# A change to a kernel

A Trainium2 kernel in Tile for eight cores. Each change is traced through the code before it is run; then its result is given, and at the end why.

## The inputs

From the reference program:

~~~python
D_MODEL = 1024
BATCH = 1
SEQ = 128
DEPTH = 1
DEC_BATCH = 1
DEC_SEQ = 512
PAST_LEN = 128
GRID_W = 64
CONV_DIM = 512
CONV_WIDTH = 31
NA_HEADS = 8
HEAD_DIM = 64
NA_DIM = NA_HEADS * HEAD_DIM
NA_KH = 8
NA_KW = 16
NA_QB = 16
NA_KB = NA_QB + NA_KW
NA_NCB = GRID_W // NA_QB
FNET_GROUPS = 4
FNET_DIM = 512
FNET_GROUP_DIM = FNET_DIM // FNET_GROUPS
N_BRANCHES = 3
IN_DIM = 2 * CONV_DIM + 3 * NA_DIM + FNET_DIM + N_BRANCHES * D_MODEL
SPLITS = (2 * CONV_DIM, 2 * CONV_DIM + NA_DIM, 2 * CONV_DIM + 2 * NA_DIM, 2 * CONV_DIM + 3 * NA_DIM, 2 * CONV_DIM + 3 * NA_DIM + FNET_DIM)
N_EXPERTS = 16
CAPACITY_FACTOR = 2
D_EXPERT = 1024
CTX_Q_BLOCK = 128
EPS = 1e-6
NEG_INF = -1e30
kernel_name = 'hybrid_diffusion_trunk_step'
_drawn_inputs = setup_float32
def setup_float32(seed: int = 0) -> dict:
    key = jax.random.key(0)
    ks = jax.random.split(key, 26)
    D = D_MODEL
    return {
        'x_prompt': _normal(ks[0], (BATCH, SEQ, D), 1.0),
        'x_sample': _normal(ks[1], (DEC_BATCH, DEC_SEQ, D), 1.0),
        'cache_k': _normal(ks[2], (DEC_BATCH, DEPTH, PAST_LEN, NA_HEADS, HEAD_DIM), 1.0),
        'cache_v': _normal(ks[3], (DEC_BATCH, DEPTH, PAST_LEN, NA_HEADS, HEAD_DIM), 1.0),
        'c': _normal(ks[4], (DEC_BATCH, D), 1.0),
        'c_ctx': _normal(ks[5], (D,), 1.0),
        'w_ada': _normal(ks[6], (DEPTH, D, 6 * D), 0.5 * D ** -0.5),
        'b_ada': _normal(ks[7], (DEPTH, 6 * D), 0.02),
        'norm1_g': 1.0 + _normal(ks[8], (DEPTH, D), 0.05),
        'w_in': _normal(ks[9], (DEPTH, D, IN_DIM), D ** -0.5),
        'conv_w': _normal(ks[10], (DEPTH, CONV_WIDTH, CONV_DIM), CONV_WIDTH ** -0.5),
        'conv_b': _normal(ks[11], (DEPTH, CONV_DIM), 0.02),
        'conv_ln_g': 1.0 + _normal(ks[12], (DEPTH, CONV_DIM), 0.05),
        'conv_ln_b': _normal(ks[13], (DEPTH, CONV_DIM), 0.02),
        'w_conv_out': _normal(ks[14], (DEPTH, CONV_DIM, D), CONV_DIM ** -0.5),
        'rpb': _normal(ks[15], (DEPTH, NA_HEADS, 2 * NA_KH - 1, 2 * NA_KW - 1), 0.1),
        'w_na_out': _normal(ks[16], (DEPTH, NA_DIM, D), NA_DIM ** -0.5),
        'w_fnet': _normal(ks[17], (DEPTH, FNET_DIM, D), FNET_DIM ** -0.5),
        'w_out': _normal(ks[18], (DEPTH, D, D), D ** -0.5),
        'norm2_g': 1.0 + _normal(ks[19], (DEPTH, D), 0.05),
        'w_router': _normal(ks[20], (DEPTH, D, N_EXPERTS), D ** -0.5),
        'b_router': _normal(ks[21], (DEPTH, N_EXPERTS), 0.01),
        'w_e_gate': _normal(ks[22], (DEPTH, N_EXPERTS, D, D_EXPERT), D ** -0.5),
        'w_e_up': _normal(ks[23], (DEPTH, N_EXPERTS, D, D_EXPERT), D ** -0.5),
        'w_e_down': _normal(ks[24], (DEPTH, N_EXPERTS, D_EXPERT, D), D_EXPERT ** -0.5),
        'final_norm_g': 1.0 + _normal(ks[25], (D,), 0.05),
    }
def setup_float32(seed=0):
    import zlib
    import numpy as np
    out = dict(_drawn_inputs(seed))
    spreads = {}
    factors = {'cache_k': 5.701,
     'cache_v': 4.771,
     'conv_b': 8.0,
     'conv_ln_g': 8.0,
     'conv_ln_b': 8.0,
     'rpb': 64.0,
     'norm2_g': 5.252,
     'b_router': 8.0}
    for name, (base, spread) in spreads.items():
        noise = np.random.default_rng([zlib.crc32(name.encode()), seed]).standard_normal(out[name].shape)
        drawn = base * np.exp(spread * noise) if base else spread * noise
        out[name] = __import__('jax').numpy.asarray(drawn.astype(out[name].dtype))
    for name, factor in factors.items():
        out[name] = (out[name] * factor).astype(out[name].dtype)
    return out
def setup_inputs():
    return {k: jnp.asarray(v).astype(jnp.bfloat16) for k, v in setup_float32(0).items()}
~~~

## The kernel

This version passes the check below. Parts that the changes do not touch are left out, as marked.

~~~python
import numpy as np
import ml_dtypes
import concourse.bass as bass
from concourse import mybir
BF = mybir.dt.bfloat16
F16 = mybir.dt.float16
F32 = mybir.dt.float32
ACT = mybir.ActivationFunctionType
OP = mybir.AluOpType
AX = mybir.AxisListType.X
GROUPS = [list(range(8))]
EPS = 1e-6
NB = ml_dtypes.bfloat16
def input_shard_spec():
    A = ("core_a", "core_b", "hbm")
    return {
        "cache_k": (None, None, None, A, None),
        "cache_v": (None, None, None, A, None),
        "rpb": (None, A, None, None),
        "conv_w": (None, None, A),
        "conv_b": (None, A),
        "w_e_gate": (None, A, None, None),
        "w_e_up": (None, A, None, None),
        "w_e_down": (None, A, None, None),
    }
def _consts():
    c = {}
    R = np.arange(8)
# ... lines 29 to 71 left out
    selq = np.zeros((128, 5, 80), np.float32)
# ... lines 73 to 82 left out
    c["iota"] = np.tile(np.arange(64, dtype=np.float32), (128, 1))
# ... lines 84 to 88 left out
LAST = {}
# ... lines 90 to 101 left out
SIZE = {BF: 2, F16: 2, F32: 4}
class _Sb:
    def __init__(self, pool):
        self.pool, self.phase, self.live = pool, 0, []
    def tile(self, shape, dt, name):
        n = SIZE[dt]
        for d in shape[1:]:
            n *= d
        n = (n + 31) // 32 * 32
        last = LAST.get(name, 99)
        assert last >= self.phase, name
        off = 0
        for o, sz, _ in sorted(t for t in self.live if t[2] >= self.phase):
            if o - off >= n:
                break
            off = max(off, o + sz)
        self.live.append((off, n, last))
        return self.pool.tile(list(shape), dt, name=name, offset=off)
DBG = []
def kernel(tc, ins, outs):
    nc = tc.nc
    K = _consts()
    with (
        tc.sbuf_pool(name="sb", bufs=1) as sbp,
        tc.sbuf_pool(name="rot", bufs=2) as rot,
        tc.psum_pool(name="pbig", bufs=2) as pbig,
        tc.psum_pool(name="pone", bufs=4) as pone,
        tc.tile_pool(name="dr", bufs=1, space=bass.MemoryType.DRAM) as dr,
    ):
        with tc.manual_schedule(engines={mybir.EngineType.PE, mybir.EngineType.Pool, mybir.EngineType.SP}):
            _body(nc, tc, ins, outs, K, _Sb(sbp), rot, pbig, pone, dr)
def _body(nc, tc, ins, outs, K, sb, rot, pbig, pone, dr):
    V, S, G, PE, SP = nc.vector, nc.scalar, nc.gpsimd, nc.tensor, nc.sync
    def big(name, dt=F32):
        return pbig.tile([128, 2, 512], F32, name=name, tag="big")
    def one(name, shape=(128, 512), dt=F32):
        return pone.tile(list(shape), dt, name=name, tag="one")
    def dump(name, ap):
        if name in DBG:
            shp = list(ap.shape)
            t = nc.dram_tensor(name, shp, ap.dtype)
            SP.dma_start(out=t[:], in_=ap)
    def wait_for(d, inst):
        tc.add_manual_dep(
            d.ins, inst.ins.name, mybir.DependencyInfo(mybir.DependencyClass.Sync, mybir.DependencyReason.DATA), reason="load order"
        )
    warm = sb.tile([128, 512], BF, name="warm")
    V.memset(warm[:], 0.0)
    xt = sb.tile([128, 5, 1024], BF, name="xt")
    def xload(eng, i):
        eng.dma_start(out=xt[:, 2 * i : 2 * i + 2], in_=ins["x_sample"][0, i * 256 : (i + 1) * 256].rearrange("(t p) f -> p t f", p=128))
    xload(SP, 0)
    crow = sb.tile([16, 128], BF, name="crow")
    S.dma_start(out=crow[0:8], in_=ins["c"][:, :].rearrange("o (k p) -> (o k) p", p=128))
    S.dma_start(out=crow[8:16], in_=ins["c_ctx"][:].rearrange("(k p) -> k p", p=128))
    idb = sb.tile([128, 128], BF, name="c_idb")
# ... lines 158 to 160 left out
    wada1 = sb.tile([128, 8, 256], BF, name="wada1")
    wadav = ins["w_ada"][0].rearrange("(k p) n -> p k n", p=128)
    badav = ins["b_ada"][0].rearrange("(a n) -> a n", n=128)
    vrow = sb.tile([64, 128], BF, name="vrow")
# ... lines 165 to 170 left out
    wab = sb.tile([128, 8, 128], BF, name="wab")
    for i in range(2):
        SP.dma_start(out=wab[:, :, 64 * i : 64 * i + 64], in_=winv[:, :, bass.ds(pid * 64 + 512 * i, 64)])
    vrow2 = sb.tile([64, 128], BF, name="vrow2")
    vrowc = sb.tile([32, 128], BF, name="vrowc")
    id2 = sb.tile([128, 64], F32, name="c_id2")
    def conv_loads():
        cwv, cbv = ins["conv_w"][0], ins["conv_b"][:, :]
        for h in range(2):
            later(lambda h=h: SP.dma_start(out=vrowc[0:31, h * 64 : h * 64 + 64], in_=cwv), True)
            later(lambda h=h: SP.dma_start(out=vrowc[31:32, h * 64 : h * 64 + 64], in_=cbv), True)
        later(lambda: SP.dma_start(out=id2[:], in_=nc.inline_tensor(K["id2"], name="k_id2")[:]))
    def vector_loads():
        later(lambda: SP.dma_start(out=vrow2[0:8], in_=ins["norm2_g"][:, :].rearrange("o (k p) -> (o k) p", p=128)), True)
        for nm, o in (("conv_ln_g", 8), ("conv_ln_b", 12)):
            later(lambda nm=nm, o=o: SP.dma_start(
                out=vrow2[o : o + 4].rearrange("c (r f) -> c r f", f=16),
                in_=ins[nm][0].rearrange("(r c f) -> c r f", r=8, f=16),
            ), True)
        later(lambda: SP.dma_start(out=vrow2[16:20], in_=badav[bass.ds(pid * 4 + 16, 4), :]), True)
    pend, chain = [], []
    def later(fn, small=False):
        if not chain:
            pend.append((fn, small))
            return
        d = fn()
        wait_for(d, chain[max(0, len(chain) - 4)])
        if not small:
            chain.append(d)
    def release(inst):
        chain.append(inst)
        for fn, small in pend:
            later(fn, small)
    def wcol(tile_, off, start, n):
        later(lambda: SP.dma_start(out=tile_[:, :, off : off + n], in_=winv[:, :, bass.ds(pid * n + start, n)]))
    def lconst(name, dt):
        a = K[name]
        d = nc.inline_tensor(a, name="k_" + name)
        t = sb.tile(list(a.shape), dt, name="c_" + name)
        w = t.shape[1]
        for o in range(0, w, 1024):
            n = min(w, o + 1024)
            later(lambda o=o, n=n: SP.dma_start(out=t[:, o:n], in_=d[:, o:n]), n - o <= 256)
        return t
    conv_loads()
    wqk = sb.tile([128, 8, 128], BF, name="wqk")
# ... lines 217 to 219 left out
    wvf = sb.tile([128, 8, 128], BF, name="wvf")
    wcol(wvf, 0, 2048, 64)
    wcol(wvf, 64, 2560, 64)
    wada2 = sb.tile([128, 8, 512], BF, name="wada2")
    for i in range(4):
        later(lambda i=i: SP.dma_start(out=wada2[:, 2 * i : 2 * i + 2], in_=wadav[:, 2 * i : 2 * i + 2, bass.ds(pid * 512 + 2048, 512)]))
    xo = sb.tile([80, 1024], BF, name="xo")
    later(lambda: SP.dma_start(out=xo[0:64], in_=ins["x_sample"][0, bass.ds(pid * 64, 64), :]))
    later(lambda: SP.dma_start(out=xo[64:80], in_=ins["x_prompt"][0, bass.ds(pid * 16, 16), :]), True)
    rp_d = dr.tile([15, 64], BF, name="rp_d")
    zt = sb.tile([15, 64], BF, name="zt")
# ... lines 231 to 234 left out
    rsh = sb.tile([128, 2, 48], BF, name="rsh")
    def rload(half):
        src = rp_d[:]
        ap = bass.AP(tensor=src.tensor, offset=src.offset + 8 * half, ap=[[1, 8], [64, 15], [1, 48]])
        later(lambda: SP.dma_start(out=rsh[0:120, half, :], in_=ap), True)
    rload(0)
    rload(1)
    idh = lconst("idh", F16)
    kcr = sb.tile([128, 64], BF, name="kcr")
    later(lambda: SP.dma_start(out=kcr[:], in_=ins["cache_k"][0, 0, :, 0, :]), True)
    vc = sb.tile([128, 64], BF, name="vc")
# ... lines 246 to 248 left out
    wg = sb.tile([128, 8, 384], BF, name="wg")
# ... lines 250 to 253 left out
    wcv = sb.tile([128, 4, 1024], BF, name="wcv")
    wna = sb.tile([128, 4, 1024], BF, name="wna")
    wfn = sb.tile([128, 4, 1024], BF, name="wfn")
    def load_br(t, nm):
        v = ins[nm][0].rearrange("(r c f) d -> c r f d", r=8, f=16)
        for c4 in range(4):
            later(lambda t=t, v=v, c4=c4: SP.dma_start(out=t[:, c4, :], in_=v[c4]))
# ... lines 261 to 264 left out
    wr = sb.tile([128, 8, 16], BF, name="wr")
    later(lambda: SP.dma_start(out=wr[:], in_=ins["w_router"][0].rearrange("(k p) e -> p k e", p=128)), True)
    brb = sb.tile([80, 16], BF, name="brb")
    later(lambda: SP.dma_start(out=brb[:], in_=ins["b_router"][0:1, :].to_broadcast([80, 16])), True)
    wout = sb.tile([128, 8, 1024], BF, name="wout")
# ... lines 270 to 273 left out
    wex = {}
    def hold(inst):
        chain.extend([inst] * 4)
    def expert_tile(nm, e):
        wex[nm, e] = sb.tile([128, 8, 1024], BF, name=f"w_{nm}{e}")
    def load_expert(nm, e, ks=range(8)):
        if (nm, e) not in wex:
            expert_tile(nm, e)
        t = wex[nm, e]
        for i in ks:
            later(lambda i=i: SP.dma_start(out=t[:, i], in_=ins["w_e_" + nm][0, e, 128 * i : 128 * i + 128]))
    onef = sb.tile([128, 128], F32, name="onef")
    mhalf = sb.tile([128, 8], F32, name="mhalf")
    uhl = sb.tile([128, 704], F16, name="uhl")
    dum = sb.tile([1, 1], F32, name="dum")
    ct = sb.tile([16, 128], F32, name="ct")
    sc2 = sb.tile([16, 128], F32, name="sc2")
    schl = sb.tile([16, 2, 128], BF, name="schl")
    sct = sb.tile([128, 4, 8], BF, name="sct")
    vt = sb.tile([128, 16], F32, name="vt")
    ss = sb.tile([128, 8], F32, name="ss")
    rst = sb.tile([128, 8], F32, name="rst")
    ms = sb.tile([128, 8], F32, name="ms")
    diag = sb.tile([128, 5, 2, 128], BF, name="diag")
    wps, misc = one("wps"), one("misc")
    ab = [one(f"ab{h}", (128, 320)) for h in range(2)]
    def keep_warm(n):
        for _ in range(n):
            PE.matmul(wps[:], warm[:, 0:128], warm[:], start=True, stop=True)
    def sum_sq(i, eng, c=slice(0, 1024), col=None):
        jk = rot.tile([128, 1024], BF, name="junk", tag="j2k")
        a = ss[:, i : i + 1] if col is None else ss[:, col : col + 1]
        if eng is S:
            S.activation(jk[:, c], xt[:, i, c], ACT.Square, accum_out=a)
        else:
            V.scalar_tensor_tensor(
                out=jk[:, c], in0=xt[:, i, c], scalar=1.0, in1=xt[:, i, c], op0=OP.mult, op1=OP.mult, accum_out=a,
            )
    def rstd(grp):
        c = slice(grp[0], grp[-1] + 1)
        V.tensor_scalar(out=ms[:, c], in0=ss[:, c], scalar1=1.0 / 1024, scalar2=EPS, op0=OP.mult, op1=OP.add)
        G.tensor_tensor(out=rst[:, c], in0=ms[:, c], in1=mhalf[:, c], op=OP.pow)
    def diag_hi(grp):
        for i in grp:
            S.activation(diag[:, i, 0], idb[:], ACT.Copy, scale=rst[:, i : i + 1])
    def diag_lo(grp):
        for i in grp:
            V.scalar_tensor_tensor(
                out=diag[:, i, 1], in0=idb[:], scalar=rst[:, i : i + 1], in1=diag[:, i, 0], op0=OP.mult, op1=OP.subtract
            )
    def mods_mm(w, n, ps):
        for a in range(n):
            for k in range(8):
                PE.matmul(ps[:, a], w[:, k, a * 128 : a * 128 + 128], sct[:, :, k], start=(k == 0), stop=(k == 7))
        return ps
    def mods_out(ps, n, bias, name):
        t = sb.tile([128, n, 2], F32, name="modt_" + name)
        V.tensor_reduce(out=t[:], in_=ps.rearrange("p j (h c) -> p j c h", h=2), axis=AX, op=OP.add)
        m = sb.tile([128, n, 2], F32, name="mod_s_" + name)
        i = V.scalar_tensor_tensor(
            out=m[:], in0=t[:], scalar=0.5, in1=bias.unsqueeze(2).to_broadcast([128, n, 2]), op0=OP.mult, op1=OP.add,
        )
        return m, i
    class Exchange:
        def __init__(self, *dsts):
            self.dsts = dsts
            self.cm = tc.collective(replica_groups=GROUPS, shared_outs=list(dsts), sems=len(dsts))
            self.cc = self.cm.__enter__()
        def send(self, i, src, sizes=None, **pat):
            cc, dst = self.cc, self.dsts[i]
            inc = cc.remote_dma_broadcast_einops(dst, src, remote_sem=cc.sems[i], sizes=sizes, **pat)
            cc.wait_inc(cc.sems[i], inc, acquire=[dst])
        def close(self):
            self.cm.__exit__(None, None, None)
    mr1 = sb.tile([128, 2, 8, 2], F32, name="mr1")
    with tc.manual_schedule(engines={mybir.EngineType.DVE, mybir.EngineType.Activation}):
# ... lines 350 to 359 left out
        V.scalar_tensor_tensor(out=sc2[:], in0=ct[:], scalar=1.0, in1=crow[:], op0=OP.add, op1=OP.mult)
        V.tensor_copy(schl[:, 0], sc2[:])
        V.tensor_tensor(out=schl[:, 1], in0=sc2[:], in1=schl[:, 0], op=OP.subtract)
# ... lines 363 to 390 left out
        acol = sb.tile([128, 8, 2], F32, name="acol")
# ... lines 392 to 395 left out
    mr2 = sb.tile([128, 4, 8, 2], F32, name="mr2")
    yr = sb.tile([128, 4, 80], F32, name="yr")
    pqr = sb.tile([128, 8, 80], F32, name="pqr")
    orr = sb.tile([128, 4, 80], F32, name="orr")
    gr = sb.tile([128, 3, 8, 80], F32, name="gr")
    kvr = sb.tile([128, 8, 2, 64], BF, name="kvr")
    cb = sb.tile([128, 1], F32, name="cb")
    cwh = sb.tile([128, 31], F32, name="cwh")
    vt2 = sb.tile([128, 64], F32, name="vt2")
    g2n, bada2 = vt2[:, 0:8], vt2[:, 16:20]
    lnh = sb.tile([128, 8], F32, name="lnh")
    dg = sb.tile([128, 31, 64], BF, name="dg")
    def conv_vectors():
        vtc_ps = one("vtc_ps", (128, 32), BF)
        PE.transpose(vtc_ps[:], vrowc[:], idb[0:32, 0:32])
        S.activation(cwh[:], vtc_ps[:, 0:31], ACT.Copy, scale=0.5)
        S.copy(cb[:], vtc_ps[:, 31:32])
    def vectors():
        vt2_ps = one("vt2_ps", (128, 64), BF)
        PE.transpose(vt2_ps[:, 0:20], vrow2[0:20], idb[0:20, 0:20])
        S.copy(vt2[:, 0:20], vt2_ps[:, 0:20])
        S.activation(lnh[:], vt2[:, 8:16], ACT.Copy, scale=0.5)
    sb.phase = 1
    hh = sb.tile([128, 8, 640], F16, name="hh")
    hl = sb.tile([128, 8, 640], F16, name="hl")
    def rmaj(ap, h):
        return ap.rearrange("p (q r j) -> p r q j", r=8, j=16)[:, 4 * h : 4 * h + 4]
    ht = [sb.tile([128, 640], F32, name=f"ht{i}") for i in range(4)]
    def ab_proj(k, s):
        for h in range(2):
            PE.matmul(
                ab[h][:].rearrange("p (r q j) -> p r q j", q=5, j=16), wab[:, k], rmaj((hh, hl)[s][:, k], h),
                start=(k == 0 and s == 0), stop=(k == 7 and s == 1),
            )
    def qk_proj(k):
        for h, (lo, n) in enumerate(((0, 512), (512, 128))):
            for s, hs in enumerate((hh, hl)):
                PE.matmul(
                    qk[:, h, 0:n], wqk[:, k], hs[:, k, lo : lo + n], start=(k == 0 and s == 0), stop=(k == 7 and s == 1)
                )
# ... lines 436 to 453 left out
        (V if k in (2, 5, 7) else G).tensor_tensor(out=hl[:, k], in0=t[:], in1=hh[:, k], op=OP.subtract)
# ... lines 455 to 481 left out
    sb.phase = 2
    m2, _ = mods_out(mods_mm(wada2, 4, one("mod_b", (128, 4, 4))[:]), 4, bada2, "b")
    xb_.send(0, m2[:], repeat="R p b c -> S p R b c")
    def bcast(name, fn, dt=F32):
        t = sb.tile([128, 8, 80], dt, name=name)
        for c, (lo, n) in enumerate(((0, 64), (64, 16))):
            fn(t[:, :, lo : lo + n], c, n)
        return t
    def b3(ap, n):
        return ap.unsqueeze(2).to_broadcast([128, 8, n])
# ... lines 492 to 494 left out
    xot = sb.tile([128, 8, 80], BF, name="xot")
    V.tensor_copy(xot[:], xo_ps[:])
    tb = sb.tile([64, 2, 320], F32, name="tb")
    uf = sb.tile([64, 8, 80], F32, name="uf")
# ... lines 499 to 512 left out
    qs = sb.tile([128, 640], F16, name="qs")
    k2 = sb.tile([128, 640], F16, name="k2")
    kl = sb.tile([64, 640], F16, name="kl")
# ... lines 516 to 518 left out
    V.scalar_tensor_tensor(out=qs[64:128], in0=qkf[0:64, 0:640], scalar=0.125, in1=qs[0:64], op0=OP.mult, op1=OP.subtract)
    V.tensor_copy(k2[0:64], k2[64:128])
    V.tensor_tensor(out=kl[:], in0=qkf[64:128, 0:640], in1=k2[64:128], op=OP.subtract)
    def tview(ap, q):
        return ap[:, q * 128 : q * 128 + 128]
    cps = one("cps", (128, 320))
# ... lines 525 to 535 left out
    ysend = sb.tile([64, 8, 80], F32, name="ysend")
# ... lines 537 to 549 left out
    kc2 = sb.tile([128, 128], BF, name="kc2")
# ... lines 551 to 559 left out
    bm = sb.tile([128, 10, 128], BF, name="bm")
# ... lines 561 to 567 left out
    osend = sb.tile([64, 8, 80], F32, name="osend")
    gs = sb.tile([128, 3, 8, 80], F32, name="gs")
    def scores(nq):
# ... lines 571 to 574 left out
        sp = one("s_ps")
# ... lines 576 to 582 left out
        nmx = rot.tile([128, 1], F32, name="nmx")
        V.tensor_reduce(out=nmx[:], in_=sp[:, 0 : nt * 128], axis=AX, op=OP.max, negate=True)
        pf = rot.tile([128, 512], F32, name="pf", tag="j2k")
        zs = rot.tile([128, 1], F32, name="zs")
        S.activation(pf[:, 0 : nt * 128], sp[:, 0 : nt * 128], ACT.Exp, bias=nmx[:], accum_out=zs[:])
        return ms_, nt, pf, zs
    def probs(nq, ms_, nt, pf, zs):
        rz = rot.tile([128, 1], F32, name="rz")
        V.reciprocal(rz[:], zs[:])
        pn = rot.tile([128, 512], F16, name="pn", tag="pn")
        V.tensor_scalar(out=pn[:, 0 : nt * 128], in0=pf[:, 0 : nt * 128], scalar1=rz[:], scalar2=None, op0=OP.mult)
        return ms_, nt, pn
    def trans(nq, ms_, nt, pn):
        pt_ps = one("pt_ps", (128, 512), F16)
        for m in range(nt):
            PE.transpose(pt_ps[:, m * 128 : m * 128 + 128], pn[:, m * 128 : m * 128 + 128], idh[:])
        pt = rot.tile([128, 512], F16, name="pt")
        (S.copy if nq % 2 else V.tensor_copy)(pt[:, 0 : nt * 128], pt_ps[:, 0 : nt * 128])
        return ms_, pt
    def values(nq, ms_, pt):
        oo = one("oo", (64, 128))
        seq = []
        for a, m in enumerate(ms_):
            seq += [(vh[:, m], a), (vl[:, m], a)]
        if nq < 4:
            seq.append((vc[:], len(ms_)))
        for n_, (vv, a) in enumerate(seq):
            PE.matmul(oo[:], vv, pt[:, a * 128 : a * 128 + 128], start=(n_ == 0), stop=(n_ == len(seq) - 1))
        S.copy(osend[:, :, nq * 16 : nq * 16 + 16], oo[:].rearrange("p (r c) -> p r c", c=16))
    gps_ = {}
    def gate(b, h):
        if h == 0:
            gps_[b] = big("gp")
        gp = gps_[b]
        for k in range(8):
            PE.matmul(gp[:, h, 0:320].rearrange("p (r q j) -> p r q j", q=5, j=16), wg[:, k, b * 128 : b * 128 + 128], rmaj(hh[:, k], h), start=(k == 0), stop=(k == 7))
        S.activation(gs[:, b, 4 * h : 4 * h + 4].rearrange("p r c -> p (r c)"), gp[:, h, 0:320], ACT.Tanh, scale=0.5)
    def gate_send(b):
        xb_.send(4 + (2, 0, 1).index(b), gs[:, b], rearrange="R p S t -> S p R t")
    with tc.manual_schedule(engines={mybir.EngineType.DVE, mybir.EngineType.Activation}):
        sx = [scores(0), scores(1)]
        pn_ = [probs(nq, *sx[nq]) for nq in range(2)]
        ysq = sb.tile([128, 4, 80], F32, name="ysq")
        yi_ = S.activation(ysq[:], yr[:], ACT.Square)
        stt = sb.tile([128, 2, 80], F32, name="stt")
# ... lines 628 to 635 left out
        vh = sb.tile([128, 5, 64], F16, name="vh")
        vl = sb.tile([128, 5, 64], F16, name="vl")
        ff = sb.tile([128, 5, 64], F16, name="ff")
        vi_ = S.copy(ff[:], vfv[:, 0:5, 64:128])
        S.copy(vh[:], vfv[:, 0:5, 0:64])
        V.tensor_tensor(out=vl[:], in0=vfv[:, 0:5, 0:64], in1=vh[:], op=OP.subtract)
        kvs = sb.tile([128, 2, 64], BF, name="kvs")
        V.tensor_copy(kvs[:, 1], vfv[:, 4, 0:64])
        gate(2, 0)
        a2c = sb.tile([128, 8, 2], F32, name="a2c")
# ... lines 646 to 651 left out
        st = sb.tile([80, 4], F32, name="st")
        V.tensor_scalar(out=st[:, 0:2], in0=st_ps[:], scalar1=1.0 / 512, scalar2=None, op0=OP.mult)
        V.tensor_tensor(out=st[:, 2:3], in0=st[:, 0:1], in1=st[:, 0:1], op=OP.mult)
        V.tensor_tensor(out=st[:, 3:4], in0=st[:, 1:2], in1=st[:, 2:3], op=OP.subtract)
        V.tensor_scalar(out=st[:, 3:4], in0=st[:, 3:4], scalar1=0.0, scalar2=EPS, op0=OP.max, op1=OP.add)
        rs = sb.tile([80, 1], F32, name="rs")
        G.tensor_tensor(out=rs[:], in0=st[:, 3:4], in1=mhalf[0:80, 0:1], op=OP.pow)
# ... lines 659 to 667 left out
        pqs = sb.tile([128, 8, 80], F32, name="pqs")
# ... lines 669 to 671 left out
        sb.phase = 3
# ... lines 673 to 685 left out
        s2f = sb.tile([128, 8, 2], F16, name="s2f")
        G.tensor_tensor(out=s2f[:], in0=mr2[:, 1], in1=s2t[:, :, 63:65], op=OP.subtract)
# ... lines 688 to 691 left out
        rsd = sb.tile([80, 2, 80], F32, name="rsd")
        V.tensor_scalar(out=rsd[:, 0], in0=idf[0:80, 0:80], scalar1=rs[:], scalar2=None, op0=OP.mult)
        V.tensor_scalar(out=rsd[:, 1], in0=idf[0:80, 0:80], scalar1=rs[:], scalar2=st[:, 0:1], op0=OP.mult, op1=OP.mult)
        rb_ps = one("rb_ps", (128, 2, 80))
        PE.matmul(rb_ps[:], onef[0:80, :], rsd[:], start=True, stop=True)
        mrs = sb.tile([128, 80], F32, name="mrs")
        V.tensor_copy(mrs[:], rb_ps[:, 1])
        yc = sb.tile([128, 4, 80], F32, name="yc")
        V.tensor_tensor(out=yc[:], in0=yr[:], in1=rb_ps[:, 0].unsqueeze(1).to_broadcast([128, 4, 80]), op=OP.mult)
        V.tensor_tensor(out=yc[:], in0=yc[:], in1=mrs[:].unsqueeze(1).to_broadcast([128, 4, 80]), op=OP.subtract)
        sx.append(scores(4))
        tp[2] = trans(2, *pn_[2])
        zc = sb.tile([128, 4, 80], F32, name="zc")
# ... lines 705 to 711 left out
        tz = sb.tile([128, 4, 80], F32, name="tz")
        S.activation(tz[:], zc[:], ACT.Tanh)
        pn_.append(probs(4, *sx[4]))
        sf = sb.tile([128, 4, 80], F32, name="sf")
        V.scalar_tensor_tensor(out=sf[:], in0=tz[:], scalar=1.0, in1=zc[:], op0=OP.add, op1=OP.mult)
        xoa = sb.tile([128, 8, 80], F32, name="xoa")
        G.tensor_tensor(out=xoa[:], in0=xot[:], in1=a2t[:], op=OP.mult)
        ga = sb.tile([128, 8, 80], F32, name="ga")
        G.tensor_tensor(out=ga[:], in0=g1t[:], in1=a2t[:], op=OP.mult)
# ... lines 721 to 725 left out
        pqh = sb.tile([128, 8, 80], F16, name="pqh")
        pql = sb.tile([128, 8, 80], F16, name="pql")
        S.copy(pqh[:], pqr[:])
        sh_ = sb.tile([128, 4, 80], F16, name="sh_")
        sl_ = sb.tile([128, 4, 80], F16, name="sl_")
        si_ = S.copy(sh_[:], sf[:])
        V.tensor_tensor(out=sl_[:], in0=sf[:], in1=sh_[:], op=OP.subtract)
        gate(1, 0)
        tp[4] = trans(4, *pn_[4])
        V.tensor_tensor(out=pql[:], in0=pqr[:], in1=pqh[:], op=OP.subtract)
# ... lines 736 to 748 left out
        zh = sb.tile([128, 4, 80], F16, name="zh")
        zl = sb.tile([128, 4, 80], F16, name="zl")
        S.copy(zh[:], z_ps[:])
        V.tensor_tensor(out=zl[:], in0=z_ps[:], in1=zh[:], op=OP.subtract)
    sb.phase = 4
# ... lines 754 to 757 left out
    selq = lconst("selq", BF)
    load_expert("gate", 1)
    load_expert("down", 0, range(4))
    fgr = sb.tile([80, 1024], BF, name="fgr")
    def proj(name, hi, lo, w, kt, split=False):
        ps = None if split else big(name)
        hs = [one(f"{name}{h}", (128, 320)) if split else ps[:, h, 0:320] for h in range(2)]
# ... lines 765 to 774 left out
    def hd(hs, half):
        return hs[half][:, 0:320].rearrange("p (d c) -> p d c", c=80)
    mc = sb.tile([128, 8, 80], F32, name="mc")
    mf = sb.tile([128, 8, 80], F32, name="mf")
    ma = sb.tile([128, 8, 80], F32, name="ma")
    mh = sb.tile([128, 8, 80], F16, name="mh")
    ml = sb.tile([128, 8, 80], F16, name="ml")
    halves = [slice(0, 4), slice(4, 8)]
    def gate_mul(t, b, ps, half):
        d = halves[half]
        V.scalar_tensor_tensor(out=t[:, d], in0=gr[:, b, d], scalar=1.0, in1=hd(ps, half), op0=OP.add, op1=OP.mult)
    oh = sb.tile([128, 4, 80], F16, name="oh")
    ol = sb.tile([128, 4, 80], F16, name="ol")
    mr2h = sb.tile([128, 2, 8], F16, name="mr2h")
    ctok = sb.tile([80, 16], F32, name="ctok")
    g2s = sb.tile([128, 1024], F16, name="g2s")
    g2p = sb.tile([128, 512], F16, name="g2p")
    with tc.manual_schedule(engines={mybir.EngineType.DVE, mybir.EngineType.Activation}):
        V.tensor_copy(mr2h[:], mr2[:, 3].rearrange("p d c -> p c d"))
        S.copy(oh[:], orr[:])
        V.tensor_tensor(out=ol[:], in0=orr[:], in1=oh[:], op=OP.subtract)
        co = proj("co", sh_, sl_, wcv, 4)
# ... lines 797 to 799 left out
        for half in range(2):
            gate_mul(mf, 2, fo, half)
            G.tensor_tensor(out=mf[:, halves[half]], in0=mf[:, halves[half]], in1=mc[:, halves[half]], op=OP.add)
        ao = proj("ao", oh, ol, wna, 4, split=True)
        for half in range(2):
            d = halves[half]
            gate_mul(ma, 1, ao, half)
            V.tensor_tensor(out=ma[:, d], in0=ma[:, d], in1=mf[:, d], op=OP.add)
            S.copy(mh[:, d], ma[:, d])
        for d in halves:
            V.tensor_tensor(out=ml[:, d], in0=ma[:, d], in1=mh[:, d], op=OP.subtract)
        ct_ps = one("ct_ps", (80, 16))
        for db in range(8):
            for s, t in enumerate((s2t, sld)):
                PE.matmul(ct_ps[:], t[:, db], wr[:, db], start=(db == 0 and s == 0), stop=(db == 7 and s == 1))
        V.tensor_tensor(out=ctok[:], in0=ct_ps[:], in1=brb[:], op=OP.add)
        ps = big("g2_ps")
        for db in range(8):
            PE.matmul(
                ps[:, db // 4, (db % 4) * 128 : (db % 4) * 128 + 128], mr2h[:, 0, db : db + 1].to_broadcast([128, 128]), idh[:],
                start=True, stop=True,
            )
        S.copy(g2s[:], ps[:].rearrange("p a b -> p (a b)"))
        ps2 = one("g2p_ps")
        for db in range(8):
            o = 64 * (db // 4)
            PE.matmul(
                ps2[o : o + 64, (db % 4) * 128 : (db % 4) * 128 + 128], mr2h[:, 1, db : db + 1].to_broadcast([128, 64]), idh[:],
                start=True, stop=True,
            )
        S.copy(g2p[:], ps2[:])
        parts = (slice(0, 4), slice(4, 6), slice(6, 8))
        mix = [one(f"mix{i}", (128, 320)) for i in range(3)]
        def mixv(d):
            i = parts.index(d)
            return mix[i][:, 0 : (d.stop - d.start) * 80].rearrange("p (d c) -> p d c", c=80)
        def zero(ap):
            PE.matmul(ap, warm[:, 0:128], warm[:, 0 : ap.shape[-1]], start=True, stop=False, skip_group_check=True)
        def mix_mm(t, ks, dbs, last=False):
            for db in dbs:
                for k in ks:
                    PE.matmul(
                        mix[max(0, db // 2 - 1)][:, (db % 4 if db < 4 else db % 2) * 80 :][:, 0:80], wout[:, k, db * 128 : db * 128 + 128], t[:, k],
                        start=False, stop=(last and k == ks[-1]), skip_group_check=True,
                    )
        for t in mix:
# ... lines 846 to 850 left out
        sb.phase = 5
        expert_tile("up", 1)
        ar = sb.tile([6, 5, 8, 16], BF, name="ar")
        ha = sb.tile([128, 5, 1024], F16, name="ha")
        chunks = (slice(0, 512), slice(512, 768), slice(768, 1024))
        crp = sb.tile([128, 1024], BF, name="crp")
        crs = [sb.tile([128, 4, c.stop - c.start], BF, name=f"cr{i}") for i, c in enumerate(chunks)]
        fin = sb.tile([128, 5, 1024], F16, name="fin")
        frr = sb.tile([128, 5, 1], F32, name="frr")
        x1 = sb.tile([128, 8, 80], F32, name="x1")
        xa = sb.tile([128, 8, 80], F32, name="xa")
        xah = sb.tile([128, 8, 80], F16, name="xah")
        xal = sb.tile([128, 8, 80], F16, name="xal")
        xsq = sb.tile([128, 8, 80], F32, name="xsq")
        x1h = sb.tile([128, 8, 80], F16, name="x1h")
        for d in parts:
# ... lines 867 to 870 left out
            V.tensor_tensor(out=xa[:, d], in0=mixv(d), in1=ga[:, d], op=OP.mult)
            (G if d.start == 0 else V).tensor_tensor(out=x1[:, d], in0=x1[:, d], in1=xot[:, d], op=OP.add)
            (G if d.start == 0 else V).tensor_tensor(out=xa[:, d], in0=xa[:, d], in1=xoa[:, d], op=OP.add)
            S.activation(xsq[:, d], x1[:, d], ACT.Square)
            S.copy(xah[:, d], xa[:, d])
        for d in parts:
            V.tensor_tensor(out=xal[:, d], in0=xa[:, d], in1=xah[:, d], op=OP.subtract)
        xc_ = Exchange(ar[:], ha[:], kvr[:], frr[:], crp[:].unsqueeze(1), *(t[:] for t in crs), *(fin[:, :, c] for c in chunks))
        q_ps = one("q_ps", (80, 2))
        lg_ps = one("lg_ps", (80, 16))
        for db in range(8):
            PE.matmul(q_ps[:, 0:1], xsq[:, db], onef[:, 0:1], start=(db == 0), stop=(db == 7))
        for s, t in enumerate((xah, xal)):
            for db in range(8):
                PE.matmul(lg_ps[:], t[:, db], wr[:, db], start=(db == 0 and s == 0), stop=(db == 7 and s == 1))
        ssum = sb.tile([80, 1], F32, name="ssum")
        V.tensor_scalar(out=ssum[:], in0=q_ps[:, 0:1], scalar1=1.0 / 1024, scalar2=EPS, op0=OP.mult, op1=OP.add)
        rs2 = sb.tile([80, 1], F32, name="rs2")
        G.tensor_tensor(out=rs2[:], in0=ssum[:], in1=mhalf[0:80, 0:1], op=OP.pow)
        hr_ps = one("hr_ps", (80, 1024), F16)
        for db in range(8):
            PE.transpose(hr_ps[:, db * 128 : db * 128 + 128], xah[:, db], idh[:])
        lg = sb.tile([80, 16], F32, name="lg")
        V.scalar_tensor_tensor(out=lg[:], in0=lg_ps[:], scalar=rs2[:], in1=ctok[:], op0=OP.mult, op1=OP.add)
        lmx = sb.tile([80, 1], F32, name="lmx")
        V.tensor_reduce(out=lmx[:], in_=lg[:], axis=AX, op=OP.max, negate=True)
        le = sb.tile([80, 16], F32, name="le")
        lz = sb.tile([80, 1], F32, name="lz")
        S.activation(le[:], lg[:], ACT.Exp, bias=lmx[:], accum_out=lz[:])
        hrow = sb.tile([80, 1024], F16, name="hrow")
        S.activation(hrow[:], hr_ps[:], ACT.Copy, scale=rs2[:])
        S.activation(dum[:], le[0:1, 0:1], ACT.Silu)
        lr = sb.tile([80, 1], F32, name="lr")
        V.reciprocal(lr[:], lz[:])
        a3 = sb.tile([80, 16, 3], BF, name="a3")
        ra = sb.tile([80, 16], F32, name="ra")
        V.tensor_scalar(out=a3[:, :, 0], in0=le[:], scalar1=lr[:], scalar2=None, op0=OP.mult)
        for o in (a3[:, :, 1], ra[:]):
            V.scalar_tensor_tensor(out=o, in0=le[:], scalar=lr[:], in1=a3[:, :, 0], op0=OP.mult, op1=OP.subtract)
        V.tensor_tensor(out=a3[:, :, 2], in0=ra[:], in1=a3[:, :, 1], op=OP.subtract)
        at_ps = one("at_ps", (48, 80), BF)
        PE.transpose(at_ps[:], a3[:].rearrange("p e t -> p (e t)"), idb[0:80, 0:80])
        at = sb.tile([48, 80], BF, name="at")
        hold(V.tensor_copy(at[:], at_ps[:]))
        load_expert("up", 1)
        load_expert("down", 0, range(4, 8))
        later(lambda: SP.dma_start(out=fgr[:], in_=ins["final_norm_g"][:].rearrange("(o d) -> o d", o=1).to_broadcast([80, 1024])))
        xc_.send(0, at[:], {"e": 6, "j": 16}, rearrange="R (S e) (q j) -> S e q R j")
        arf = ar[:].rearrange("p q r j -> p (q r j)")
        xc_.send(1, hrow[:], {"j": 16}, repeat="R (q j) f -> S (R j) q f")
        G.tensor_copy(x1h[:], x1[:])
        sb.phase = 6
        wp2 = one("wp2")
        def warm2(n, w=512):
            for _ in range(n):
                PE.matmul(wp2[:, 0:w], warm[:, 0:128], warm[:, 0:w], start=True, stop=True)
        warm2(4)
        rk = sb.tile([128, 5, 2], F32, name="rk")
        oh_s = sb.tile([128, 4, 2, 64], F16, name="oh_s")
        oh_p = sb.tile([128, 2, 64], F16, name="oh_p")
        V.memset(oh_p[:], 0.0)
        act = {}
        for e in range(2):
            act[e] = sb.tile([128, 8, 96], BF, name=f"act{e}")
# ... lines 935 to 939 left out
        ac = sb.tile([128, 5, 2], F32, name="ac")
        V.tensor_copy(ac[:], ac_ps)
        ach = sb.tile([128, 5, 2], F16, name="ach")
        S.copy(ach[:], ac[:])
        gv = sb.tile([128, 2], F32, name="gv")
# ... lines 945 to 949 left out
        def rank(e, q):
            n = 512 if q < 4 else 128
            jk = rot.tile([128, 512], BF, name="cmpj", tag="pn")
            V.scalar_tensor_tensor(
                out=jk[:, 0:n], in0=abp[e][:, q // 4, 0:n], scalar=ac[:, q, e : e + 1],
                in1=(tri[:, q * 512 : q * 512 + 512] if q < 4 else trip[:]),
                op0=OP.subtract, op1=OP.is_gt, accum_out=rk[:, q, e : e + 1],
            )
        def one_hot(e, q):
            r = rk[:, q, e : e + 1]
            if q < 4:
                V.tensor_scalar(out=oh_s[:, q, e], in0=iota[:], scalar1=r, scalar2=None, op0=OP.is_equal)
            else:
                V.tensor_scalar(
                    out=oh_p[:, :, e * 32 : e * 32 + 16], in0=iota[:, 0:16].unsqueeze(1).to_broadcast([128, 2, 16]),
                    scalar1=r, scalar2=None, op0=OP.is_equal,
                )
        xs, xgp = {}, {}
        def gather(e, q):
            if q == 4:
                xgp[e] = [one(f"xs_ps{e}{h}", (128, 320)) for h in range(2)]
                for h in range(2):
                    zero(xgp[e][h][:])
            for db in range(8):
                o = xgp[e][db // 4][:, (db % 4) * 80 : (db % 4) * 80 + 80]
                PE.matmul(
                    o[:, 0:64] if q < 4 else o[:, 64:80], ha[:, q, db * 128 : db * 128 + 128],
                    oh_s[:, q, e] if q < 4 else oh_p[:, 0, e * 32 : e * 32 + 16],
                    start=False, stop=(q in (3, 4)), skip_group_check=True,
                )
        def gathered(e):
            xs[e] = sb.tile([128, 8, 80], F16, name=f"xs{e}")
            for h, d in enumerate(halves):
                V.tensor_tensor(out=xs[e][:, d], in0=xgp[e][h][:].rearrange("p (d c) -> p d c", c=80), in1=s2t[:, d], op=OP.add)
        qs_ = (4, 0, 1, 2, 3)
        warm2(4)
        rank(0, 4)
        for n_, q in enumerate(qs_):
            if q != 3:
                rank(0, qs_[n_ + 1])
# ... lines 990 to 997 left out
    def gate_up(e):
        for q in range(4):
            PE.matmul(gv_ps[e * 64 : e * 64 + 64, 0:1], oh_s[:, q, e], ach[:, q, e : e + 1], start=(q == 0), stop=(q == 3))
        sgt = sb.tile([128, 8, 80], F32, name=f"sg{e}")
        for half in range(2):
            ps = [one(f"{nm}ps", (128, 4, 80)) for nm in ("g", "u")]
            for nm, p_ in zip(("gate", "up"), ps):
                for f4 in range(4):
                    fb = half * 4 + f4
                    for k in range(8):
                        PE.matmul(p_[:, f4], wex[nm, e][:, k, fb * 128 : fb * 128 + 128], xs[e][:, k], start=(k == 0), stop=(k == 7))
            f = slice(half * 4, half * 4 + 4)
            S.activation(sgt[:, f], ps[0][:], ACT.Silu)
            V.tensor_tensor(out=act[e][:, f, 0:80], in0=sgt[:, f], in1=ps[1][:], op=OP.mult)
    load_expert("down", 1)
    xc_.send(2, kvs[:], repeat="R p a f -> S p R a f")
    for a in range(2):
        SP.dma_start(out=outs[2 + a][0, 0], in_=kvr[:, :, a, :])
# ... lines 1016 to 1024 left out
    owt = sb.tile([128, 4, 128], BF, name="owt")
    owtp = sb.tile([128, 128], BF, name="owtp")
    sb.phase = 7
    with tc.manual_schedule(engines={mybir.EngineType.DVE, mybir.EngineType.Activation}):
        V.tensor_copy(gv[:], gv_ps)
        owt_ps = one("owt_ps", (128, 4, 128), F16)
        for q in range(4):
            PE.transpose(owt_ps[:, q], oh_s[:, q].rearrange("p e c -> p (e c)"), idh[:])
        S.copy(owt[:], owt_ps[:])
        owtp_ps = one("owtp_ps", (128, 128), F16)
        PE.transpose(owtp_ps[:], oh_p[:].rearrange("p h c -> p (h c)"), idh[:])
        S.copy(owtp[:], owtp_ps[:])
        yp = sb.tile([128, 512], BF, name="yp")
        yss = [sb.tile([128, c.stop - c.start], BF, name=f"ys{i}") for i, c in enumerate(chunks)]
        cbt = [sb.tile([128, 4, c.stop - c.start], BF, name=f"cbt{i}") for i, c in enumerate(chunks)]
        cbp = sb.tile([128, 1024], BF, name="cbp")
        def down(i):
            c = chunks[i]
            sp = one("ysp")[:, 0 : c.stop - c.start]
            for fb in range(8):
                for e in range(2):
                    PE.matmul(sp[e * 64 : e * 64 + 64], act[e][:, fb, 0:64], wex["down", e][:, fb, c], start=(fb == 0), stop=(fb == 7))
            V.scalar_tensor_tensor(out=yss[i][:], in0=sp, scalar=gv[:, 0:1], in1=g2s[:, c], op0=OP.mult, op1=OP.mult)
        def down_prompt():
            pp = one("ypp")
            for fb in range(8):
                for h in range(2):
                    for e in range(2):
                        o = h * 64 + e * 32
                        PE.matmul(pp[o : o + 32], act[e][:, fb, 64:96], wex["down", e][:, fb, h * 512 : h * 512 + 512], start=(fb == 0), stop=(fb == 7))
            V.scalar_tensor_tensor(out=yp[:], in0=pp[:], scalar=gv[:, 1:2], in1=g2p[:], op0=OP.mult, op1=OP.mult)
        def combine(i):
            c = chunks[i]
            w = c.stop - c.start
            for a in range(2):
                cp = big("cp")[:].rearrange("p a b -> p (a b)")
                for b in range(2):
                    PE.matmul(cp[:, b * w : b * w + w], owt[:, 2 * a + b], yss[i][:], start=True, stop=True)
                if w < 512:
                    (S.copy if a else V.tensor_copy)(cbt[i][:, 2 * a : 2 * a + 2], cp[:, 0 : 2 * w].rearrange("p (q f) -> p q f", q=2))
                else:
                    for b in range(2):
                        (S.copy if a else V.tensor_copy)(cbt[i][:, 2 * a + b], cp[:, b * w : b * w + w])
            xc_.send(5 + i, cbt[i][:], {"j": 16}, rearrange="R (S j) q f -> S (R j) q f")
        def combine_prompt():
            for h in range(2):
                cp = one("cpp")
                PE.matmul(cp[:], owtp[64 * h : 64 * h + 64], yp[64 * h : 64 * h + 64], start=True, stop=True)
                (S.copy if h else V.tensor_copy)(cbp[:, h * 512 : h * 512 + 512], cp[:])
            xc_.send(4, cbp[:].unsqueeze(1), {"j": 16}, rearrange="R (S j) q f -> S (R j) q f")
        def finish(i):
            c = chunks[i]
            w = c.stop - c.start
            x2 = one("x2", (80, 512))
            for d in range(w // 128):
                PE.matmul(x2[:, d * 128 : d * 128 + 128], x1h[:, c.start // 128 + d], idh[:], start=(d == 0), stop=False, skip_group_check=True)
            for q in (4, 0, 1, 2, 3):
                PE.matmul(x2[:, 0:w], selq[:, q * 80 : q * 80 + 80], crs[i][:, q] if q < 4 else crp[:, c], start=False, stop=(q == 3), skip_group_check=True)
            xg = sb.tile([80, w], F16, name=f"xg{i}")
            def scaled():
                V.scalar_tensor_tensor(out=xg[:], in0=x2[:, 0:w], scalar=rs2[:], in1=fgr[:, c], op0=OP.mult, op1=OP.mult)
                xc_.send(8 + i, xg[:], {"j": 16}, repeat="R (q j) f -> S (R j) q f")
            if i < 2:
                scaled()
            S.activation(j2[:, 0:w], x2[:, 0:w], ACT.Square, scale=rs32[:], accum_out=fs[:, i : i + 1])
            if i == 2:
                scaled()
        j2 = sb.tile([80, 512], BF, name="j2")
        fs = sb.tile([80, 3], F32, name="fs")
        rs32 = sb.tile([80, 1], F32, name="rs32")
        eps2 = sb.tile([80, 1], F32, name="eps2")
        fv = sb.tile([80, 2], F32, name="fv")
        V.tensor_scalar(out=rs32[:], in0=rs2[:], scalar1=1.0 / 32, scalar2=None, op0=OP.mult)
        V.tensor_scalar(out=eps2[:], in0=rs2[:], scalar1=rs2[:], scalar2=EPS, op0=OP.mult, op1=OP.mult)
        down(0)
        down_prompt()
        combine(0)
        down(1)
        combine_prompt()
        down(2)
        combine(1)
        combine(2)
        finish(0)
        finish(1)
        V.scalar_tensor_tensor(out=fv[:, 0:1], in0=fs[:, 0:1], scalar=eps2[:], in1=fs[:, 1:2], op0=OP.add, op1=OP.add)
        finish(2)
        sb.phase = 8
        V.tensor_tensor(out=fv[:, 1:2], in0=fv[:, 0:1], in1=fs[:, 2:3], op=OP.add)
        fr = sb.tile([80, 1], F32, name="fr")
        G.tensor_tensor(out=fr[:], in0=fv[:, 1:2], in1=mhalf[0:80, 0:1], op=OP.pow)
        xc_.send(3, fr[:], {"j": 16}, repeat="R (q j) f -> S (R j) q f")
        xc_.close()
        ysm = outs[1][0].rearrange("(r q j) f -> q r j f", r=8, j=16)
        ob = sb.tile([128, 5, 1024], BF, name="ob")
        for q in range(5):
            if q != 3:
                V.tensor_scalar(out=ob[:, q], in0=fin[:, q], scalar1=frr[:, q], scalar2=None, op0=OP.mult)
            else:
                S.activation(ob[:, q], fin[:, q], ACT.Copy, scale=frr[:, q])
        for q in (0, 1, 2, 3, 4):
            (S if q == 3 else SP).dma_start(out=ysm[q] if q < 4 else outs[0][0], in_=ob[:, q])
~~~

## The check

Each version is built for the chip and then run in the instruction-level simulator with its race detector on. The run must end, and the outputs must be finite and agree with the reference within bounds. A version can fail by a data race, a semaphore race, a deadlock, NaN or inf, wrong values, a read of memory that it has not written, or a refusal by the build. The simulator fills memory that was never written with NaN and refuses most reads of bytes that still belong to an earlier tile. Tile gives a tile its slot at its first write; tiles of one tag take their slots in the order in which the code first writes them, while other ready work may be reordered; a deadlock over slots is found when the kernel is built.

## Change 1, to the kernel above

~~~diff
--- before.py
+++ after.py
@@ -852,9 +852,9 @@
         expert_tile("up", 1)
         ar = sb.tile([6, 5, 8, 16], BF, name="ar")
         ha = sb.tile([128, 5, 1024], F16, name="ha")
-        chunks = (slice(0, 512), slice(512, 768), slice(768, 1024))
+        chunks = [slice(i * 256, i * 256 + 256) for i in range(4)]
         crp = sb.tile([128, 1024], BF, name="crp")
-        crs = [sb.tile([128, 4, c.stop - c.start], BF, name=f"cr{i}") for i, c in enumerate(chunks)]
+        crs = [sb.tile([128, 4, 256], BF, name=f"cr{i}") for i in range(4)]
         fin = sb.tile([128, 5, 1024], F16, name="fin")
         frr = sb.tile([128, 5, 1], F32, name="frr")
         x1 = sb.tile([128, 8, 80], F32, name="x1")
@@ -1035,16 +1035,15 @@
         PE.transpose(owtp_ps[:], oh_p[:].rearrange("p h c -> p (h c)"), idh[:])
         S.copy(owtp[:], owtp_ps[:])
         yp = sb.tile([128, 512], BF, name="yp")
-        yss = [sb.tile([128, c.stop - c.start], BF, name=f"ys{i}") for i, c in enumerate(chunks)]
-        cbt = [sb.tile([128, 4, c.stop - c.start], BF, name=f"cbt{i}") for i, c in enumerate(chunks)]
+        yss = [sb.tile([128, 256], BF, name=f"ys{i}") for i in range(4)]
+        cbt = [sb.tile([128, 4, 256], BF, name=f"cbt{i}") for i in range(4)]
         cbp = sb.tile([128, 1024], BF, name="cbp")
         def down(i):
-            c = chunks[i]
-            sp = one("ysp")[:, 0 : c.stop - c.start]
+            sp = one("ysp")[:, 0:256]
             for fb in range(8):
                 for e in range(2):
-                    PE.matmul(sp[e * 64 : e * 64 + 64], act[e][:, fb, 0:64], wex["down", e][:, fb, c], start=(fb == 0), stop=(fb == 7))
-            V.scalar_tensor_tensor(out=yss[i][:], in0=sp, scalar=gv[:, 0:1], in1=g2s[:, c], op0=OP.mult, op1=OP.mult)
+                    PE.matmul(sp[e * 64 : e * 64 + 64], act[e][:, fb, 0:64], wex["down", e][:, fb, chunks[i]], start=(fb == 0), stop=(fb == 7))
+            V.scalar_tensor_tensor(out=yss[i][:], in0=sp, scalar=gv[:, 0:1], in1=g2s[:, chunks[i]], op0=OP.mult, op1=OP.mult)
         def down_prompt():
             pp = one("ypp")
             for fb in range(8):
@@ -1053,18 +1052,14 @@
                         o = h * 64 + e * 32
                         PE.matmul(pp[o : o + 32], act[e][:, fb, 64:96], wex["down", e][:, fb, h * 512 : h * 512 + 512], start=(fb == 0), stop=(fb == 7))
             V.scalar_tensor_tensor(out=yp[:], in0=pp[:], scalar=gv[:, 1:2], in1=g2p[:], op0=OP.mult, op1=OP.mult)
+        cps = {}
         def combine(i):
-            c = chunks[i]
-            w = c.stop - c.start
+            cps[i] = [big("cp")[:, 0] if i < 3 else one("cp3")[:] for a in range(2)]
+            for q in range(4):
+                PE.matmul(cps[i][q // 2][:, q % 2 * 256 : q % 2 * 256 + 256], owt[:, q], yss[i][:], start=True, stop=True)
+        def combined(i):
             for a in range(2):
-                cp = big("cp")[:].rearrange("p a b -> p (a b)")
-                for b in range(2):
-                    PE.matmul(cp[:, b * w : b * w + w], owt[:, 2 * a + b], yss[i][:], start=True, stop=True)
-                if w < 512:
-                    (S.copy if a else V.tensor_copy)(cbt[i][:, 2 * a : 2 * a + 2], cp[:, 0 : 2 * w].rearrange("p (q f) -> p q f", q=2))
-                else:
-                    for b in range(2):
-                        (S.copy if a else V.tensor_copy)(cbt[i][:, 2 * a + b], cp[:, b * w : b * w + w])
+                (S.copy if a else V.tensor_copy)(cbt[i][:, 2 * a : 2 * a + 2], cps[i][a].rearrange("p (q f) -> p q f", q=2))
             xc_.send(5 + i, cbt[i][:], {"j": 16}, rearrange="R (S j) q f -> S (R j) q f")
         def combine_prompt():
             for h in range(2):
@@ -1072,46 +1067,61 @@
                 PE.matmul(cp[:], owtp[64 * h : 64 * h + 64], yp[64 * h : 64 * h + 64], start=True, stop=True)
                 (S.copy if h else V.tensor_copy)(cbp[:, h * 512 : h * 512 + 512], cp[:])
             xc_.send(4, cbp[:].unsqueeze(1), {"j": 16}, rearrange="R (S j) q f -> S (R j) q f")
-        def finish(i):
-            c = chunks[i]
-            w = c.stop - c.start
-            x2 = one("x2", (80, 512))
-            for d in range(w // 128):
-                PE.matmul(x2[:, d * 128 : d * 128 + 128], x1h[:, c.start // 128 + d], idh[:], start=(d == 0), stop=False, skip_group_check=True)
-            for q in (4, 0, 1, 2, 3):
-                PE.matmul(x2[:, 0:w], selq[:, q * 80 : q * 80 + 80], crs[i][:, q] if q < 4 else crp[:, c], start=False, stop=(q == 3), skip_group_check=True)
-            xg = sb.tile([80, w], F16, name=f"xg{i}")
-            def scaled():
-                V.scalar_tensor_tensor(out=xg[:], in0=x2[:, 0:w], scalar=rs2[:], in1=fgr[:, c], op0=OP.mult, op1=OP.mult)
-                xc_.send(8 + i, xg[:], {"j": 16}, repeat="R (q j) f -> S (R j) q f")
-            if i < 2:
-                scaled()
-            S.activation(j2[:, 0:w], x2[:, 0:w], ACT.Square, scale=rs32[:], accum_out=fs[:, i : i + 1])
-            if i == 2:
-                scaled()
-        j2 = sb.tile([80, 512], BF, name="j2")
-        fs = sb.tile([80, 3], F32, name="fs")
+        x2s = {}
+        def x2_mm(i):
+            x2s[i] = one("x2", (80, 512))[:, 0:256]
+            for d in range(2):
+                PE.matmul(x2s[i][:, d * 128 : d * 128 + 128], x1h[:, 2 * i + d], idh[:], start=(d == 0), stop=False, skip_group_check=True)
+            for q in (0, 2, 4, 1, 3):
+                r = slice(q // 2 * 32, min(q // 2 * 32 + 32, 80))
+                PE.matmul(
+                    x2s[i][r], selq[:, q * 80 + r.start : q * 80 + r.stop], crs[i][:, q] if q < 4 else crp[:, chunks[i]],
+                    start=False, stop=True, skip_group_check=True,
+                )
+        def scaled(i):
+            xg = sb.tile([80, 256], F16, name=f"xg{i}")
+            V.scalar_tensor_tensor(out=xg[:], in0=x2s[i], scalar=rs2[:], in1=fgr[:, chunks[i]], op0=OP.mult, op1=OP.mult)
+            xc_.send(9 + i, xg[:], {"j": 16}, repeat="R (q j) f -> S (R j) q f")
+        def square(i):
+            S.activation(j2[:], x2s[i], ACT.Square, scale=rs32[:], accum_out=fs[:, i : i + 1])
+        j2 = sb.tile([80, 256], BF, name="j2")
+        fs = sb.tile([80, 4], F32, name="fs")
         rs32 = sb.tile([80, 1], F32, name="rs32")
         eps2 = sb.tile([80, 1], F32, name="eps2")
-        fv = sb.tile([80, 2], F32, name="fv")
+        fv = sb.tile([80, 3], F32, name="fv")
         V.tensor_scalar(out=rs32[:], in0=rs2[:], scalar1=1.0 / 32, scalar2=None, op0=OP.mult)
         V.tensor_scalar(out=eps2[:], in0=rs2[:], scalar1=rs2[:], scalar2=EPS, op0=OP.mult, op1=OP.mult)
+        down_prompt()
         down(0)
-        down_prompt()
+        combine_prompt()
+        down(1)
         combine(0)
-        down(1)
-        combine_prompt()
+        combined(0)
         down(2)
         combine(1)
+        combined(1)
+        down(3)
         combine(2)
-        finish(0)
-        finish(1)
+        combined(2)
+        x2_mm(0)
+        scaled(0)
+        combine(3)
+        combined(3)
+        square(0)
+        x2_mm(1)
+        scaled(1)
+        square(1)
         V.scalar_tensor_tensor(out=fv[:, 0:1], in0=fs[:, 0:1], scalar=eps2[:], in1=fs[:, 1:2], op0=OP.add, op1=OP.add)
-        finish(2)
+        x2_mm(2)
+        scaled(2)
+        square(2)
+        V.tensor_tensor(out=fv[:, 1:2], in0=fv[:, 0:1], in1=fs[:, 2:3], op=OP.add)
+        x2_mm(3)
+        scaled(3)
+        square(3)
         sb.phase = 8
-        V.tensor_tensor(out=fv[:, 1:2], in0=fv[:, 0:1], in1=fs[:, 2:3], op=OP.add)
         fr = sb.tile([80, 1], F32, name="fr")
-        G.tensor_tensor(out=fr[:], in0=fv[:, 1:2], in1=mhalf[0:80, 0:1], op=OP.pow)
+        G.tensor_scalar(out=fr[:], in0=fs[:, 3:4], scalar1=fv[:, 1:2], scalar2=-0.5, op0=OP.add, op1=OP.pow)
         xc_.send(3, fr[:], {"j": 16}, repeat="R (q j) f -> S (R j) q f")
         xc_.close()
         ysm = outs[1][0].rearrange("(r q j) f -> q r j f", r=8, j=16)
~~~

### Trace

1. The diff, hunk by hunk:
- `chunks` becomes four slices of 256. `crs` becomes four `[128, 4, 256]` tiles, so `Exchange` gets 13 destinations in place of 11.
- `yss` and `cbt` become four tiles each. `down(i)` uses `one("ysp")[:, 0:256]`.
- `combine` fills two PSUM tiles (`big("cp")[:, 0]`, or `one("cp3")` for i = 3). `combined` copies and sends. The name `cps` is rebound to a dict.
- `finish` splits into `x2_mm`, `scaled` and `square`. The selection matmuls write row ranges of 32, 32 and 16. Fin sends use index `9 + i`.
- `j2` narrows, and `fs` and `fv` widen. The call order changes, with prompt work first.
- The last Pool op becomes `G.tensor_scalar` with add, then pow.

2. Destination indices. The list is `ar` 0, `ha` 1, `kvr` 2, `frr` 3, `crp` 4, `crs` 5 to 8, `fin` chunks 9 to 12. `send(5 + i)` with i = 0..3 hits 5..8, and `9 + i` hits 9..12. `send(3, fr)` and `send(4, cbp)` keep their places. Each index is sent once, so each `cc.sems[i]` has one increment stream and one wait. Shapes: `cbt[i]` `[128,4,256]` maps to `crs[i]` `[128,4,256]`, and `xg` `[80,256]` maps to `fin[:, :, c]` with f = 256. The indices agree. Two more semaphores against 256 per core is small; the builder's own limit is not printed.

3. SBUF space and lifetimes. `crs` was 4096 + 2048 + 2048 = 8192 bytes and is now 4 × 2048 = 8192. `cbt` is the same at 8192, `yss` 2048 in both versions, and `xg` 2048 in both. `j2` falls from 1024 to 512. `fs` and `fv` stay within one 32-byte unit. `LAST` is left out; the fourth tiles `cr3`, `ys3`, `cbt3` and `xg3`, if absent from it, get 99 by `LAST.get(name, 99)`, which keeps them live longer and cannot trip the assert. That holds at most 5120 extra bytes into phase 8, when only `fr` and `ob` are added. The full total cannot be formed.

4. Does the rebinding of `cps` break an earlier user? The first `cps = one("cps", (128, 320))` is a PSUM tile of the convolution in phase 2; `cps = {}` runs in phase 7. The printed later code uses no `cps` in between, and Python binds it only when that line runs. The lines 525 to 535 are left out, but they run earlier. No clash is visible.

5. `down(i)`. i = 0 reads `wex["down", e][:, fb, 0:256]` and i = 3 reads 768:1024; every column is covered once. `g2s[:, chunks[i]]` matches `yss[i]`. The two e groups start in rows 0:64 and 64:128, different quadrants, so one `start` does not clear the other's bits.

6. `combine(i)`. For q = 0..3, the tile `cps[i][q // 2]` takes columns 0:256 or 256:512, exactly one bank. The second `start=True` in a bank clears bits of the first half. Does that lose data? The PSUM page of the Trainium skill says only bits are cleared, and each region here has a single matmul, so no partial sum follows. `combined` reads a = 0 as q 0, 1 and a = 1 as q 2, 3, into `cbt[i][:, 2 * a : 2 * a + 2]`. The order is right.

7. Slots of `big` (2). `combine(0)` writes both tiles, and `combined(0)` reads both. `combine(1)` writes next and waits for those copies, which stand before it on V and S. The same holds for i = 2. No wait points forward.

8. Slots of `one` (4), first-write order: `owt_ps`, `owtp_ps`, `ypp`, `ysp0`, `cpp`, `cpp`, `ysp1`, `ysp2`, `ysp3`, `x2_0`, `cp3a`, `cp3b`, `x2_1`, `x2_2`, `x2_3`. The suspicion: `x2_0` stays live across `combine(3)`, since `square(0)` follows `combined(3)`. In rotation `cp3a` needs `ysp1` and `cp3b` needs `ysp2`, both released by the `scalar_tensor_tensor` of their `down`. `x2_1` needs `ysp3`, likewise; `x2_2` and `x2_3` need slots freed by the copies in `combined(3)` or by `square(0)`, all issued earlier. Every release is earlier in program order, so no cycle arises.

9. Can the eight cores wait on each other? PE reaches `x2_mm(0)` before `combine(3)`. It needs `crs[0]` and `crp`, sent by `combined(0)` and `combine_prompt()`, which precede it on all cores. `send(9)` then precedes `send(8)`, and needs only chunk 0 and the prompt. `x2_mm(3)` needs `send(8)`, issued before. No core needs something sent behind its own wait.

10. Row-limited selection. `r` is 0:32 for q = 0, 1; 32:64 for q = 2, 3; and 64:80 for q = 4. Could nonzero columns of `selq` be cut off? The fill of `selq` is left out. The printed row layout is `"R (q j) f -> S (R j) q f"` with j = 16, so tile q belongs in rows 16q..16q+15: 0–15, 16–31, 32–47, 48–63 and 64–79. Each lies inside its `r`. The slice for q = 4 ends at column 400, which is the width. For the function to be right in the passing code, tile q must add nothing to other rows, so the dropped columns must be zero.

11. Accumulation bits of `x2`. d = 0 starts with M = 80, so by the PSUM page the bank's bits clear over partitions 0 to 95 and columns 0:128 are set. d = 1 finds clear bits at 128:256, overwrites and sets them. Then five matmuls with `start=False` add over 256 columns: q = 0 to rows 0–31, q = 2 to 32–63, q = 4 to 64–79, then q = 1 and q = 3. Does `stop=True` at q = 0 spoil q = 1 in the same rows? The same page measures `last_mm` as having no effect, and `skip_group_check=True` stands on each. Zero columns of `selq` add 0 to rows outside the 16. The x1 term enters each row once.

12. PE placement. Output starts 0, 32 and 64 are legal column tiles; K is 128 throughout, so all are one row tile, and the skill's row-tile collision does not arise. Matmuls complete in program order, so q = 1 follows q = 0. M = 16 at partition 64 fits one 32-column strip.

13. Readers of `x2`. `scaled(i)` on V and `square(i)` on S read one bank. Two engines reading one bank and quadrant at once would collide, but both access the same tile and Tile serializes two engines on one bank of a tensor. `j2` is rewritten only by S. `fs` columns 0..3 are each written once.

14. The norm. `fv0` = fs0 + eps2 + fs1, and `fv1` = fv0 + fs2; Pool computes (fs3 + fv1) to the power -0.5. Formerly the three squares summed the same 1024 columns, raised to `mhalf`. The value agrees. `fs[:, 3:4]` is written by `square(3)`, `fv[:, 1:2]` by the V op before it. Both are SBUF, legal for Pool, `[80,1]` FP32, all starting at partition 0. Pool already runs `pow` as tensor_tensor; a tensor pointer scalar plus an immediate with `pow` on Pool is unproved by printed lines, and the Trainium skill does not say it is barred. `fv[:, 2]` is never written and never read.

15. Does `fr` share bytes with `fs`, now read by the instruction that writes `fr`? That needs `LAST["fs"]` to be 7, which is left out; the old code also read `fs` after `sb.phase = 8`, and read `fv` in the very op that wrote `fr`. Nothing printed puts them together.

16. Weighing. No certain fault was found. The riskiest new access is the row-limited accumulation into `x2s[i][r]`; it closes with `r = slice(q // 2 * 32, min(q // 2 * 32 + 32, 80))` against the 16q layout. Second is the Pool `tensor_scalar` with `pow`, a residual refusal risk. The forecast is a pass.

Verdict before the run: it passes the check (chance of passing: 86 in 100).

### Result

The version was refused by the build.

~~~text
AssertionError: tensor_scalar on nc.gpsimd: op0=add and op1=pow must each be one of bypass, add, subtract, mult, max, min, is_equal, is_gt, is_ge, is_le, is_lt, the Pool engine's TENSOR_SCALAR op set (neuron-cc: NCC_IXCG966 "Instruction engine check failed (Pool)"; a bit-vector op pair is a Vector-engine-only form there, NCC_IBIR766). not_equal and the bit-vector ops run on nc.vector.tensor_scalar; divide, pow, mod and abs_max on neither engine's tensor_scalar
~~~

## Trying a fix

The message names `tensor_scalar` on `nc.gpsimd` with op0=add and op1=pow. Of these, add is in the listed Pool set and pow is not; the message bars pow from both engines' `tensor_scalar`. Step 14 left this form unproved and step 16 accepted it as a residual risk. The change folded the last sum `fs[:, 3:4]` + `fv[:, 1:2]` and the power -0.5 into one `G.tensor_scalar`, in place of the `G.tensor_tensor` pow against `mhalf`. Moving it to Vector would be refused too. A repair can supply the sum of all four squares as a tensor and raise it by the form already used for `rs` and `rs2`. `fv` has an unused third column for the sum, and Vector made the previous sum. No other printed `G.tensor_scalar` exists.

~~~diff
--- before.py
+++ after.py
@@ -1121,6 +1121,7 @@
         square(3)
         sb.phase = 8
+        V.tensor_tensor(out=fv[:, 2:3], in0=fv[:, 1:2], in1=fs[:, 3:4], op=OP.add)
         fr = sb.tile([80, 1], F32, name="fr")
-        G.tensor_scalar(out=fr[:], in0=fs[:, 3:4], scalar1=fv[:, 1:2], scalar2=-0.5, op0=OP.add, op1=OP.pow)
+        G.tensor_tensor(out=fr[:], in0=fv[:, 2:3], in1=mhalf[0:80, 0:1], op=OP.pow)
         xc_.send(3, fr[:], {"j": 16}, repeat="R (q j) f -> S (R j) q f")
         xc_.close()
~~~

The refused form is gone: Vector adds into `fv[:, 2:3]`, and Pool raises it with the `tensor_tensor` pow that the passing kernel used at this place. `fv` is already `[80, 3]`, so no space is added, and `mhalf`, `fs` and `fv` were all read in phase 8 before. The refusal came while the code was traced, so a scheduling, slot, space or race fault of the four-chunk order could still be hidden. The trace's count of slots and sends found none. Chance of passing: 86 in 100.

The patched version passed the check.

The run confirms that the four-chunk order, the 13 destinations and the row-limited matmuls pass once the Pool pow has a permitted form; the patched version was not run on a chip. The patch cures the fault for the check. It gives up the fusion: Vector makes one more addition before Pool's power. That addition could also be a Pool `tensor_tensor` add, which no run tested.

## Why change 1 failed

The rule that decides the case comes from the message alone: both operators of a Pool `tensor_scalar` must belong to that instruction's own set, and the build asserts this whatever the schedule or the data. Before the change, the last sum was a `V.tensor_tensor` and the power a `G.tensor_tensor` against `mhalf`, so no Pool `tensor_scalar` stood on these lines.

On a chip. The build refuses this version, so no program exists and nothing reaches a chip.

The trace in hindsight. Step 14 stood at the right line and went wrong. It called `pow` in a Pool `tensor_scalar` "unproved by printed lines", then went on, and step 16 filed it as "a residual refusal risk". Absence of a bar was taken for permission. The printed code gave a strong hint: the powers in `rst`, `rs`, `rs2` and the old `fr` are each a Pool `tensor_tensor` against `mhalf`, a tensor passed as exponent where an immediate would be simpler. The passing kernel, as far as it is printed, has no `G.tensor_scalar`. That points to the restriction without proving it.

Step 16's ranking was also wrong: it called the row-limited matmuls into `x2s[i][r]` the riskiest, yet they stand unchanged in the patched version, which passed. The releases that step 8 names all stand earlier in program order, `square(0)` included.

To carry over. When a change fuses two operations into one Pool `tensor_scalar`, check each operator against that instruction's own set on that engine: `pow` accepted in a Pool `tensor_tensor` does not make it legal there.
